# A change to a kernel

A Trainium2 kernel in raw Bass. Each change is traced through the code before it is run; then its result is given, and at the end why.

## The inputs

From the reference program:

~~~python
D_MODEL = 1024
BATCH = 1
SEQ = 256
DEPTH = 2
D_A = 512
CONV_WIDTH = 3
H_B = 4
DK_B = 128
DV_B = 128
D_BK = H_B * DK_B
D_BV = H_B * DV_B
HGRN_CHUNK = 16
G_C = 4
GC_CH = 128
D_C = G_C * GC_CH
SGU_CHUNK = 128
D_FF = 2816
N_EXPERTS = 8
TOP_K = 2
D_FF_EXPERT = 2816
N_DENSE = (DEPTH + 1) // 2
N_MOE = DEPTH // 2
N_IN = 3 * D_A + 2 * D_BK + 2 * D_BV + 2 * D_C + 3 * D_MODEL
EPS = 1e-6
LB_FLOOR = 1e-30
kernel_name = "hybrid_conv_hgrn2_gmlp_moe_adaln"
_drawn_inputs = setup_inputs
def setup_inputs(seed: int = 0) -> dict:
    key = jax.random.key(seed)
    ks = jax.random.split(key, 32)
    f32 = jnp.float32
    def nrm(k, shape, scale):
        return jax.random.normal(k, shape, f32) * scale
    return {
        "x": nrm(ks[0], (BATCH, SEQ, D_MODEL), 1.0),
        "c": nrm(ks[1], (BATCH, D_MODEL), 1.0),
        "ada_w": nrm(ks[2], (DEPTH, D_MODEL, 6 * D_MODEL), D_MODEL ** -0.5),
        "ada_b": nrm(ks[3], (DEPTH, 6 * D_MODEL), 0.02),
        "norm_mix_w": 1.0 + nrm(ks[4], (DEPTH, D_MODEL), 0.02),
        "norm_ffn_w": 1.0 + nrm(ks[5], (DEPTH, D_MODEL), 0.02),
        "w_in": nrm(ks[6], (DEPTH, D_MODEL, N_IN), D_MODEL ** -0.5),
        "conv_w": nrm(ks[7], (DEPTH, CONV_WIDTH, D_A), CONV_WIDTH ** -0.5),
        "hgrn_lb_logits": nrm(ks[8], (DEPTH, D_BK), 0.5),
        "hgrn_norm_w": 1.0 + nrm(ks[9], (DEPTH, D_BV), 0.02),
        "sgu_norm_w": 1.0 + nrm(ks[10], (DEPTH, D_C), 0.02),
        "sgu_w": nrm(ks[11], (DEPTH, G_C, SGU_CHUNK, SGU_CHUNK), SGU_CHUNK ** -0.5),
        "sgu_b": 1.0 + nrm(ks[12], (DEPTH, G_C, SGU_CHUNK), 0.1),
        "w_br_a": nrm(ks[13], (DEPTH, D_A, D_MODEL), D_A ** -0.5),
        "w_br_b": nrm(ks[14], (DEPTH, D_BV, D_MODEL), D_BV ** -0.5),
        "w_br_c": nrm(ks[15], (DEPTH, D_C, D_MODEL), D_C ** -0.5),
        "w_o": nrm(ks[16], (DEPTH, D_MODEL, D_MODEL), D_MODEL ** -0.5),
        "ffn_w1": nrm(ks[17], (N_DENSE, D_MODEL, D_FF), D_MODEL ** -0.5),
        "ffn_w3": nrm(ks[18], (N_DENSE, D_MODEL, D_FF), D_MODEL ** -0.5),
        "ffn_w2": nrm(ks[19], (N_DENSE, D_FF, D_MODEL), D_FF ** -0.5),
        "moe_router_w": nrm(ks[20], (N_MOE, D_MODEL, N_EXPERTS), D_MODEL ** -0.5),
        "moe_router_b": nrm(ks[21], (N_MOE, N_EXPERTS), 0.01),
        "moe_w1": nrm(ks[22], (N_MOE, N_EXPERTS, D_MODEL, D_FF_EXPERT), D_MODEL ** -0.5),
        "moe_w3": nrm(ks[23], (N_MOE, N_EXPERTS, D_MODEL, D_FF_EXPERT), D_MODEL ** -0.5),
        "moe_w2": nrm(ks[24], (N_MOE, N_EXPERTS, D_FF_EXPERT, D_MODEL), D_FF_EXPERT ** -0.5),
        "final_norm_w": 1.0 + nrm(ks[25], (D_MODEL,), 0.02),
    }
def setup_inputs(seed=0):
    import zlib
    import numpy as np
    out = dict(_drawn_inputs(seed))
    spreads = {}
    factors = {'hgrn_lb_logits': 3.821,
     'hgrn_norm_w': 14.009,
     'sgu_norm_w': 17.71,
     'moe_router_b': 33.455,
     'final_norm_w': 7.944,
     'norm_ffn_w': 3.29}
    for name, (base, spread) in spreads.items():
        noise = np.random.default_rng([zlib.crc32(name.encode()), seed]).standard_normal(out[name].shape)
        drawn = base * np.exp(spread * noise) if base else spread * noise
        out[name] = __import__('jax').numpy.asarray(drawn.astype(out[name].dtype))
    for name, factor in factors.items():
        out[name] = (out[name] * factor).astype(out[name].dtype)
    return out
~~~

## The kernel

This version passes the check below. Parts that the changes do not touch are left out, as marked.

~~~python
from contextlib import ExitStack
import concourse.bass as bass
from concourse import mybir
P = 128
F32 = mybir.dt.float32
F32R = mybir.dt.float32r
I32 = mybir.dt.int32
U32 = mybir.dt.uint32
U8 = mybir.dt.uint8
ALU = mybir.AluOpType
ACT = mybir.ActivationFunctionType
AX_X = mybir.AxisListType.X
T = 256
TT = T // P
D = 1024
KD = D // P
HB = 4
FF = 2816
NF = FF // P
NE = 8
# ... lines 21 to 23 left out
NLEV = 9
CAP = 128
JEX = -(-T // CAP) - 1
# ... lines 27 to 35 left out
HEAD_GROUPS = ["f", "q", "ab", "ac", "ah", "i", "v", "u", "g"]
# ... lines 37 to 48 left out
SPL = 6
AHEAD = SPL - 1
assert NPC % RAW == 0 and NPC % SPL == 0 and NPC % 3 == 0
NADA = 6 * DEPTH
# ... lines 53 to 60 stand in the diff
NORM_SUMS = [7, 6, 11]
LAST_ROWS = 3
# ... lines 63 to 72 left out
ROUTE_AT = [12, 18, 24, 32]
GATHER_AT = HID + 8
# ... lines 75 to 88 stand in the diff
                plan += [((l, "gate" + b, 2 * hh + tt), "A") for tt in range(TT)]
                plan += [((l, "y" + b, 2 * hh + tt), "D") for tt in range(TT)]
        plan += [((l, "wo", j), "D") for j in range(4)]
        if l == 0:
            plan += [(("ffn", j), "D") for j in range(NF)] + [(("mod", s), "D") for s in NORM_SUMS]
    plan += [(("xtok", j), "A") for j in range(3)] + [("logits", "D")]
    plan += [(("htok", j), "A") for j in range(4)] + [(("xtok", 3), "A"), ("rank", "D")]
    plan += [(("g2", j), "A") for j in range(2)]
    return plan
def event_plan():
    plan = []
    for l in range(DEPTH):
# ... lines 101 to 108 left out
        if l == 0:
            plan += [(("ada", FFN_ADA[0]), "D")]
            plan += [("down0", "D"), ("down1", "D")]
    plan += [("gather0", "tokens")]
    return plan
UNITS = unit_plan()
EVENTS = event_plan()
UNIT_AT = {k: n for n, (k, _) in enumerate(UNITS)}
EVENT_AT = {k: n for n, (k, _) in enumerate(EVENTS)}
# ... lines 118 to 124 stand in the diff
            signal[key] = ("used", used, used)
        elif kind in ("i", "v", "ffn", "gatea", "gateb", "gatec", "ya", "yb", "yc"):
            used += (2 if kind[0] == "y" else 4) if key[-1] % 2 == 0 else 0
            signal[key] = ("used", used, used)
        elif kind in HEAD_GROUPS or kind == "wo":
            used += (3, 1, 2, 2)[key[-1]] if kind == "wo" else 2
            signal[key] = ("used", used, used)
# ... lines 132 to 136 left out
SIGNAL, NSPLIT = unit_signals()
USED0 = NSPLIT
def dense_pieces():
# ... lines 140 to 145 left out
    for h in range(2):
        for piece in START:
            s, half, p = piece
# ... lines 149 to 153 left out
    for l in range(DEPTH):
        for g in HEAD_GROUPS:
            if l == 0 and g in START_GROUPS:
# ... lines 157 to 160 left out
                out += [("split", "w_in", l, q * 512, COLS[g] + 256 * j, 256) for j in range(2) for q in range(2)]
            if g == "f":
# ... lines 163 to 169 stand in the diff
        for b in BRANCHES:
            ada = section() if b != BRANCHES[0] else []
# ... lines 172 to 190 left out
RAW0 = len(PIECES)
SPLIT_POS = [pos for pos, p in enumerate(PIECES) if p[0] == "split"]
# ... lines 193 to 199 stand in the diff
FFN_END = SIGNAL["ffn", NF - 1][2]
FILL_FROM = FFN_END - 10
ZERO_AT = {SPLIT_POS[FILL_FROM + 2 * n]: b for n, b in enumerate(ZERO_BLOCKS)}
assert len(SPLIT_POS) == NSPLIT and len(ADA_POS) == NADA * KD - len(DIRECT)
def emptied(plan, upto, who):
    return sum(1 for _, w in plan[:upto + 1] if w == who)
def program(nc, x, c, ada_w, ada_b, norm_mix_w, norm_ffn_w, w_in, conv_w, lb_logits, hgrn_norm_w,
# ... lines 207 to 209 left out
    with ExitStack() as ctx:
        def sb(name, shape, dt=F32):
            return ctx.enter_context(nc.sbuf_tensor(name, shape, dt))
        def sem(name):
            return ctx.enter_context(nc.semaphore(name))
        psU = [ctx.enter_context(nc.psum_tensor(f"psU{i}", [P, 512], F32)) for i in range(4)]
        psA = [ctx.enter_context(nc.psum_tensor(f"psA{i}", [P, 512], F32)) for i in range(4)]
# ... lines 217 to 221 left out
        with ExitStack() as dense:
            hS = dense.enter_context(nc.sbuf_tensor("hS", [P, 2, KD, T], F32R))
            merged = dense.enter_context(nc.sbuf_tensor("merged", [P, KD, T], F32))
# ... lines 225 to 233 left out
        work = sb("work", [P, 10, 1024])
        sc = sb("sc", [P, 3, HB, P])
        masks = sb("masks", [P, NLEV - 1, P], U8)
        masks_back = sb("masks_back", [P, NLEV - 1, P], U8)
# ... lines 238 to 245 left out
        ones = sb("ones", [P, P])
        tri = sb("tri", [P, P])
        rstd = sb("rstd", [P, T])
        vst = sb("vst", [P, 8])
# ... lines 250 to 256 stand in the diff
        cur = sb("cur", [P, 8])
        slots = sb("slots", [P, CAP])
        items = sb("items", [P, MAXI + 1])
        itemi = sb("itemi", [P, MAXI + 1], I32)
        nitem = sb("nitem", [P, 1], I32)
# ... lines 262 to 266 left out
        stored = sb("stored", [P, 1])
# ... lines 268 to 272 left out
        FB, KB, QB, GB, QT, KT, ITOK, AB, AC, AH = (work[:, j, :] for j in range(10))
        VTOK, UB, GS, YB, OSQ, OSD = AB, AC, KB, FB, KT, QT
# ... lines 275 to 278 left out
        stackA = merged[:, 0, 0:P]
        stackB = merged[:, 1, 0:P]
# ... lines 281 to 287 stand in the diff
        scf = sc[:, :, :, :].rearrange("p a b c -> p (a b c)")
        gwT = scf[:, 0:T]
        sel = scf[:, 2 * T:2 * T + 4 * CAP].rearrange("p (a t s) -> p a t s", a=2, t=TT)
        ada1 = work[:, 9, :]
        scale_acc = work[:, 3, :]
        norm_acc = {s: merged[:, 4 * n:4 * n + 4, :].rearrange("p a b -> p (a b)") for n, s in enumerate(NORM_SUMS[:2])}
        factor = work[:, 3, 0:T].rearrange("p (t m) -> p t m", t=TT)
        g2bc = work[:, 7, :]
        g2col = work[:, 8, :]
        fwbc = adacc[:, :]
        xrow1 = work[:, 9, :]
        yg = work[:, 0:4, :]
# ... lines 300 to 308 left out
        s_sqsum = sem("squares_summed")
        s_dn = sem("down_first_bank_of_pair_ready")
# ... lines 311 to 318 stand in the diff
        s_rms = sem("row_roots_ready")
        s_rdiag = sem("row_factors_ready")
        s_pool = sem("pool_step")
        s_const = sem("constants_ready")
        s_unit = sem("unit_ready")
        s_uA = sem("act_unit_emptied")
# ... lines 325 to 327 left out
        s_eD = sem("dve_event_emptied")
        s_cact = sem("cact_ready")
# ... lines 330 to 336 left out
        s_v = sem("dve_step")
# ... lines 338 to 365 left out
        s_raw = [sem(f"piece{i}_loaded") for i in range(RAW)]
# ... lines 367 to 380 left out
        s_add = sem("scatter_added")
# ... lines 382 to 387 stand in the diff
        stacks = [
# ... lines 389 to 404 left out
        def _(sp):
            xr = x[0].rearrange("(t p) d -> p t d", p=P)
            sp.dma_start(xrow, xr).then_inc(s_x, 16)
# ... lines 408 to 411 left out
            def released(pos):
                use = PIECES[pos][0]
                if use == "split":
                    sp.wait_ge(s_lo, ordinal[pos] + 1)
                elif use[0] in ("ada", "start"):
                    sp.wait_ge(s_afree, ada_n[pos] + 1)
                else:
                    sp.wait_ge(s_mpc, use[1] + 1)
            for pos, (_, name, l, row, col, cols) in enumerate(PIECES):
# ... lines 421 to 423 left out
                src = tensors[name][l, row:row + k * P, col:col + cols].rearrange("(k p) n -> p k n", p=P)
                sp.dma_start(raw[:, pos % RAW, :].rearrange("p (k n) -> p k n", k=k), src) \
# ... lines 426 to 433 stand in the diff
                if pos == MORE_AT:
                    for dst, more in more_small:
                        sp.dma_start(dst, more).then_inc(s_more, 16)
                if pos in ZERO_AT:
                    sp.wait_ge(s_sc, 2)
                    table, row = ZERO_AT[pos]
                    sp.dma_start({"x": xrows, "y": yrows}[table][row:row + P, :], scf[:, 0:D]).then_inc(s_fill, 16)
# ... lines 441 to 451 left out
            def load_piece(n, k, src):
                slot = (RAW0 + n) % RAW
                if k < 4:
                    sp.dma_start(raw[:, slot, :].rearrange("p (k n) -> p k n", k=k), src).then_inc(s_raw[slot], 16)
                else:
                    for which in range(2):
                        half = raw[:, slot, :].rearrange("p (k w n) -> p k w n", k=2, w=2)[:, :, which, :]
# ... lines 459 to 487 left out
            for tt in range(TT):
                for o in FINAL[tt]:
                    done += 1
                    sp.wait_ge(s_fin, done)
                    sp.dma_start(out[0, tt * P:(tt + 1) * P, o], oacc[:, tt, o]).then_inc(s_out, 16)
            sp.wait_ge(s_out, 16 * done)
        @block.gpsimd
        def _(pool):
            step = 0
            def link(ins):
                nonlocal step
                step += 1
                ins.then_inc(s_pool, 1)
                pool.wait_ge(s_pool, step)
            pool.memset(ones[:, :], 1.0).then_inc(s_const, 1)
# ... lines 503 to 510 stand in the diff
            pool.iota(slots[:, :], pattern=[[1, CAP]], base=1, channel_multiplier=0,
                      allow_small_or_imprecise_dtypes=True).then_inc(s_const, 1)
            pool.iota(small[:, 8:16], pattern=[[1, NE]], base=0, channel_multiplier=0,
                      allow_small_or_imprecise_dtypes=True).then_inc(s_const, 1)
            pool.iota(ov[:, 0, :], pattern=[[0, JEX], [1, NE]], base=1, channel_multiplier=0,
# ... lines 516 to 522 stand in the diff
            pool.dma_start(yrows[YROWS - 1:YROWS, :], scf[0:1, 0:D]).then_inc(s_yst, 16)
            pool.memset(stored[:, :], 0.0).then_inc(s_ye, 1)
            pool.wait_ge(s_ev, EVENT_AT[("ada", 9)] + 1)
            pool.dma_start(fwbc, final_norm_w.rearrange("(a d) -> a d", a=1).to_broadcast([P, D])).then_inc(s_fw, 16)
            pool.wait_ge(s_idx, 1)
            pool.wait_ge(s_uA, emptied(UNITS, UNIT_AT[("htok", 3)], "A"))
# ... lines 529 to 552 left out
        def _(pe):
            units, events, pieces = [0], [0], [0]
            def open_unit(key):
                n = units[0]
                assert UNITS[n][0] == key, (key, UNITS[n])
                if n >= 4:
                    who = UNITS[n - 4][1]
                    pe.wait_ge(s_uA if who == "A" else s_uD, emptied(UNITS, n - 4, who))
                units[0] += 1
                return psU[n % 4]
            def open_event(key):
                n = events[0]
                assert EVENTS[n][0] == key, (key, EVENTS[n])
                if n >= 2:
                    who = EVENTS[n - 2][1]
                    pe.wait_ge(s_eA if who == "A" else s_eD, emptied(EVENTS, n - 2, who))
                events[0] += 1
                return psA[2 * (n % 2)], psA[2 * (n % 2) + 1]
# ... lines 571 to 626 left out
            def turn_merged(l, i, bank):
# ... lines 628 to 630 left out
                for m in range(2):
                    col = (2 * i + m) % 4 * P
                    for tt in range(TT):
                        row = merged[:, 4 * (i // 2) + 2 * tt:4 * (i // 2) + 2 * tt + 2, :].rearrange("p a b -> p (a b)")
# ... lines 635 to 656 left out
            def fill(bank, count):
                for _ in range(count):
                    mm(bank[:, 0:P], ident[:, :], ones[:, :], True, True)
# ... lines 660 to 670 left out
            def half_section(s, h):
                acc = ada1 if s else adacc
                bank = psA[2 * (EVENT_AT["half", h] % 2) + 1 - s]
                first = (s, h) not in [piece[:2] for piece in DIRECT]
                pe.wait_ge(s_afree, max(i for i, piece in enumerate(PRODUCTS) if piece[:2] == (s, h)) + 1)
                for m in range(4):
                    last = mm(bank[:, m * WIDE:(m + 1) * WIDE], acc[:, (4 * h + m) * P:(4 * h + m + 1) * P], ones[:, 0:WIDE],
                              first, m == 3)
                    first = False
                last.then_inc(s_half if s else s_ev, 1)
            def stream(bank, count):
                for _ in range(count):
                    mm(bank[:, 0:T], ones[:, :], sgub[:, 0, 0:2, :].rearrange("p g t -> p (g t)"), True, True)
            def row_factors(bank):
                pe.wait_ge(s_rdiag, 1)
                for tt in range(TT):
# ... lines 687 to 698 stand in the diff
                            if n == 0 and m == 0 and k % 2 == 0:
                                pe.wait_ge(s_hf, k // 2 + 1)
# ... lines 701 to 712 stand in the diff
                            if n == 0 and m == 0:
                                pe.wait_ge(s_h, kk + 1)
                            last = tile(banks[n][:, m * T:(m + 1) * T], w, 4 + kk, kk * 256 + m * P, False, kk == 3)
                    last.then_inc(s_used, 1)
# ... lines 717 to 722 stand in the diff
                for h in range(HB):
                    o = slice(h * P, (h + 1) * P)
                    if j == 0:
                        mm(banks[0][:, o], KB[:, h * T:h * T + P], QB[:, h * T:h * T + P], True, True)
                        last = mm(banks[1][:, o], KT[:, HB * P + h * P:HB * P + (h + 1) * P], QB[:, h * T + P:(h + 1) * T], True, True)
                    elif j < NLEV - 1:
                        last = mm(banks[0][:, o], KT[:, o], QT[:, o], True, True)
                    else:
                        last = mm(banks[0][:, o], KT[:, h * T:h * T + P], QT[:, h * T + P:(h + 1) * T], True, True)
                last.then_inc(s_ev, 1)
            def sgu_mix(l):
                pe.wait_ge(s_uD, emptied(UNITS, UNIT_AT[(l, "v", 1)], "D"))
# ... lines 735 to 741 left out
            def attend(l):
                pe.wait_ge(s_eD, emptied(EVENTS, EVENT_AT[(l, "lev", NLEV - 1)], "D"))
# ... lines 744 to 753 left out
            def head_stat(l):
                pe.wait_ge(s_osq, l + 1)
                banks = open_event((l, "ostat"))
                for j in range(2):
                    last = mm(banks[j][:, :], ones[:, :], OSQ[:, j * 512:(j + 1) * 512], True, True)
                last.then_inc(s_ev, 1)
            def mixer(l):
                if l == 0:
                    bank, _ = open_event((0, "norm1"))
                    open_event(("half", 0))
                    fill(bank, FILL_SCALE)
                    direct_piece(0)
# ... lines 766 to 773 stand in the diff
                def chunk(k):
                    pe.wait_ge(s_h, 2 * KD * l + k + 1)
# ... lines 776 to 781 stand in the diff
                    rows = g in ("i", "v")
                    run = project_rows(lambda j: (l, g, j), g == "i") if rows else \
                        project(lambda j: (l, g, j), chunk if g == "f" else None)
                    for j in run:
                        if lev < NLEV and (g, j) not in NO_LEVEL:
                            level(l, lev)
                            lev += 1
# ... lines 789 to 793 left out
                for n, b in enumerate(BRANCHES):
                    for hh in range(2):
                        half_rows([open_unit((l, "gate" + b, 2 * hh + tt)) for tt in range(TT)], 4, hS)
                        if (n, hh) == (2, 1):
                            scale, spare0 = open_event(("ada", 6 * l + 4))
# ... lines 799 to 829 left out
            def dense_ffn():
# ... lines 831 to 868 left out
                for j in range(4):
                    if j == 3:
                        stat, _ = open_event((1, "norm1"))
# ... lines 872 to 880 left out
                scale = open_unit(("mod", NORM_SUMS[0]))
# ... lines 882 to 915 left out
            def turn_rows(key, src, j):
                bank = open_unit((key, j))
                tt, half = j // 2, j % 2
# ... lines 919 to 966 left out
            def scatter(j):
                tt, half = j // 2, j % 2
# ... lines 969 to 1046 left out
        def _(act):
            step = [0]
            def link(ins):
                step[0] += 1
                ins.then_inc(s_a, 1)
                act.wait_ge(s_a, step[0])
            split_now = [0]
            def high_parts(upto):
                for n in range(split_now[0], min(upto, NSPLIT)):
# ... lines 1056 to 1059 left out
                    copy(split[:, n % SPL, 0, :], raw[:, pos % RAW, :]).then_inc(s_hi, 1)
                split_now[0] = max(split_now[0], min(upto, NSPLIT))
            def unit(key):
                kind, count, used = SIGNAL[key]
                upto = used + (3 if key in START_UNITS else AHEAD)
                if "gate" in str(key):
                    upto = used + 3
                elif key[0] == "ffn":
                    upto = used + 4
# ... lines 1069 to 1075 stand in the diff
                return psA[2 * (n % 2)], psA[2 * (n % 2) + 1]
            def copy(o, i):
                return act.activation(o, i, ACT.Copy)
            act.dma_start(stackC[0:KD, :], c.rearrange("b (r p) -> (b r) p", p=P)).then_inc(s_c, 16)
            for dst, src in stacks:
                act.dma_start(dst, src).then_inc(s_small, 16)
            act.wait_ge(s_const, 1)
            act.activation(early[:, 0:1], ones[:, 0:1], ACT.Sigmoid)
            act.activation(cact[:, :], unit("c")[:, 0:KD], ACT.Sigmoid).then_inc(s_cact, 1)
            for j in range(4):
                copy(xT[:, 2 * j:2 * j + 2, :].rearrange("p a b -> p (a b)"), unit(("x", j))[:, :]).then_inc(s_uA, 1)
            copy(vecs[:, :], unit(("vec", 0))[:, 0:NA_ROWS + NB_ROWS]).then_inc(s_uA, 1)
            act.wait_ge(s_x, 16)
            for tt in range(TT):
                link(act.activation(work[:, 7, :], xrow[:, tt, :], ACT.Square, accum_out=vst[:, tt:tt + 1]))
            act.wait_ge(s_lbsig, 1)
            act.activation(lbs[:, 1, 0, :], lbs[:, 1, 1, :], ACT.Sigmoid).then_inc(s_cact, 1)
            def std(o, i, n):
# ... lines 1094 to 1099 stand in the diff
                    high_parts(h)
                    act.wait_ge(s_eD, emptied(EVENTS, EVENT_AT["half", h], "D"))
                    for k in range(4 * h, 4 * h + 4):
                        act.wait_ge(s_xr, k + 1)
                        ins = act.activation(hS[:, 0, k, :] if h else merged[:, k, :], merged[:, k, :], ACT.Identity,
                                             bias=mod[:, 0, k:k + 1])
                        if k % 2:
                            ins.then_inc(s_hh if h else s_hf, 2 if h else 1)
                    for k in (0, 2) if h == 0 else ():
                        act.wait_ge(s_hf, k // 2 + 1)
                        copy(hS[:, 0, k:k + 2, :].rearrange("p a b -> p (a b)"),
                             merged[:, k:k + 2, :].rearrange("p a b -> p (a b)")).then_inc(s_hh, 2)
                high_parts(4)
            def norm(l, second):
                used = SIGNAL[l, "wo", 3][2] if second else FFN_END + NF if l else 0
# ... lines 1115 to 1127 left out
                bank, _ = event((l, "norm2" if second else "norm1"))
                std(rstd[:, :], bank[:, 0:T], D).then_inc(s_eA, 1)
                high_parts(used + (SPL if second else 4))
                for k in range(KD):
# ... lines 1132 to 1134 left out
                    dst = merged[:, k, :] if experts else hS[:, 0, k, :]
                    ins = act.activation(dst, merged[:, k, :], ACT.Identity, bias=mod[:, l, sh:sh + 1])
                    ins.then_inc(s_hh, 1)
            def half(buf, j):
                return buf[:, j * 512:(j + 1) * 512]
            def branch_high(l, n):
                act.wait_ge(s_y, 3 * l + n + 1)
                src = {"a": AH, "c": UB, "b": YB}[BRANCHES[n]]
                copy(yS[:, 0, :, :].rearrange("p a b -> p (a b)"), src).then_inc(s_yh, 1)
            def mixer(l):
# ... lines 1145 to 1148 left out
                for g in HEAD_GROUPS:
                    for j in range(2):
                        if g == "ah":
                            continue
# ... lines 1153 to 1159 stand in the diff
                            link(act.activation(sig[:, 2 + j, :], bank[:, :], ACT.Square, accum_out=vst[:, j:j + 1]))
                            std(vst[:, 2 + j:3 + j], vst[:, j:j + 1], 512).then_inc(s_vst, 1)
                        else:
                            if g == "u" and j == 0:
                                act.wait_ge(s_y, 3 * l + 1)
                            copy(half({"ab": AB, "ac": AC, "i": ITOK, "u": UB}[g], j), bank[:, :]).then_inc(s_uA, 1)
                        if (g, j) == ("u", 1):
                            branch_high(l, 0)
                        if (g, j) == ("ab", 1):
                            act.wait_ge(s_h, KD * (2 * l + 1))
                            for part in range(2):
                                copy(h_back[:, part, :, :], hS[:, part, :, T - 1:P - 1:-1]).then_inc(s_back, 1)
                        if (g, j) == ("g", 0):
                            banks = event((l, "ostat"))
                            std(half(OSD, 0), banks[0][:, :], P)
                            std(half(OSD, 1), banks[1][:, :], P).then_inc(s_eA, 1)
                        if (g, j) == ("u", 0):
                            banks = event((l, "o"))
                            act.activation(half(OSQ, 0), banks[0][:, :], ACT.Square)
                            act.activation(half(OSQ, 1), banks[1][:, :], ACT.Square).then_inc(s_osq, 1)
# ... lines 1180 to 1279 left out
            for tt in range(TT):
                act.wait_ge(s_add, 2 * tt + 2)
                act.activation(work[:, 8 + tt, :], oacc[:, tt, :], ACT.Square, accum_out=vst[:, tt:tt + 1]).then_inc(s_a, 1)
# ... lines 1283 to 1286 left out
        def _(dve):
            step = [0]
            def link(ins):
                step[0] += 1
                ins.then_inc(s_v, 1)
            def settle():
                dve.wait_ge(s_v, step[0])
            split_now = [0]
            def low_parts(upto):
                for n in range(split_now[0], min(upto, NSPLIT)):
                    dve.wait_ge(s_hi, n + 1)
                    TTN(split[:, n % SPL, 1, :], raw[:, SPLIT_POS[n] % RAW, :],
                        split[:, n % SPL, 0, :].bitcast(F32), ALU.subtract).then_inc(s_lo, 1)
                split_now[0] = max(split_now[0], min(upto, NSPLIT))
            def unit(key):
                kind, count, used = SIGNAL[key]
# ... lines 1303 to 1308 stand in the diff
                return psU[UNIT_AT[key] % 4]
            def lows_beside(key):
                low_parts(SIGNAL[key][2] + (2 if key in START_UNITS else AHEAD - 1))
            def unit_done(key):
                dve.wait_ge(s_uD, emptied(UNITS, UNIT_AT[key], "D"))
            def event(key):
                n = EVENT_AT[key]
                dve.wait_ge(s_ev, n + 1)
                return psA[2 * (n % 2)], psA[2 * (n % 2) + 1]
            TTN, TS, STT = dve.tensor_tensor, dve.tensor_scalar, dve.scalar_tensor_tensor
# ... lines 1319 to 1342 stand in the diff
            link(dve.memset(lbs[:, 0, 2, :], LB_FLOOR))
# ... lines 1344 to 1350 stand in the diff
                link(TS(lbs[:, 1, 2, :], lbs[:, 1, 0, :], LB_FLOOR, None, ALU.max))
                settle()
            def product(s, k):
# ... lines 1354 to 1357 left out
                if k == 0:
                    if s > 1 and s % 6 != 4 and s not in norm_acc:
                        last = [t for t in ADA_ORDER if t != 1 and t % 6 != 4 and t not in norm_acc]
                        last = last[last.index(s) - 1]
                        dve.wait_ge(*((s_unit, SIGNAL["mod", last][1]) if last in NORM_SUMS else
                                      (s_ev, EVENT_AT[("ada", last) if last else ("half", 1)] + 1)))
                    TS(acc, raw[:, pos % RAW, :], cact[:, 0:1], None, ALU.mult).then_inc(s_afree, 1)
                else:
                    dve.wait_ge(s_afree, n)
                    STT(acc, raw[:, pos % RAW, :], cact[:, k:k + 1], acc, ALU.mult, ALU.add).then_inc(s_afree, 1)
            def modulate(s):
                l, part = s // 6, s % 6
# ... lines 1370 to 1373 left out
                dst = mod[:, l, 8 * part:8 * part + 8]
# ... lines 1375 to 1411 left out
            def start_products(ns):
                for n in ns:
                    s, h, p = PRODUCTS[n]
                    pos = ADA_POS[n]
                    acc = (ada1 if s else adacc[:, :])[:, 512 * h:512 * (h + 1)]
                    dve.wait_ge(s_raw[pos % RAW], 16 * (pos // RAW + 1))
                    for kk in range(2):
                        src, by = raw[:, pos % RAW, 512 * kk:512 * (kk + 1)], cact[:, 2 * p + kk:2 * p + kk + 1]
                        if (p, kk) == (0, 0):
                            link(TS(acc, src, by, None, ALU.mult))
                        elif kk == 0:
                            dve.wait_ge(s_afree, n)
                            link(STT(acc, src, by, acc, ALU.mult, ALU.add))
                        else:
                            settle()
                            STT(acc, src, by, acc, ALU.mult, ALU.add).then_inc(s_afree, 1)
            def modulate_half(s, h):
# ... lines 1429 to 1433 left out
                dst = mod[:, 0, 8 * s + 4 * h:8 * s + 4 * h + 4]
                sums = bank[:, 0:4 * WIDE].rearrange("p (m r) -> p m r", r=WIDE)[:, :, 0]
                TTN(dst, sums, vecs[:, ADA_B + 8 * s + 4 * h:ADA_B + 8 * s + 4 * h + 4], ALU.add).then_inc(s_v if s else s_eD, 1)
                if s:
# ... lines 1438 to 1440 left out
                    STT(wm[:, 0, 0, 4 * h:4 * h + 4], dst, 1.0, vecs[:, w:w + 4], ALU.add, ALU.mult).then_inc(s_mod, 1)
            def start_chunks(h, ks):
                dve.wait_ge(s_mod, h + 1)
                for k in ks:
                    STT(merged[:, k, :], xT[:, k, :], wm[:, 0, 0, k:k + 1], rstd[:, :], ALU.mult,
                        ALU.mult).then_inc(s_xr, 1)
            def start_norm():
                start_products(range(2))
                dve.wait_ge(s_uA, 5)
                TTN(lbs[:, 1, 1, :], vecs[:, LB_ROW + HB:LB_ROW + 2 * HB], vecs[:, LB_ROW:LB_ROW + HB],
                    ALU.subtract).then_inc(s_lbsig, 1)
# ... lines 1452 to 1454 left out
                settle()
# ... lines 1456 to 1469 stand in the diff
                low_parts(1)
                for k in range(4, KD):
                    norm_low(0, 0, k)
                low_parts(3)
                for k in (0, 2):
                    dve.wait_ge(s_hh, k + 2)
                    TTN(hS[:, 1, k:k + 2, :].rearrange("p a b -> p (a b)"), merged[:, k:k + 2, :].rearrange("p a b -> p (a b)"),
                        hS[:, 0, k:k + 2, :].rearrange("p a b -> p (a b)").bitcast(F32), ALU.subtract).then_inc(s_h, 2)
            def norm_low(l, second, k):
# ... lines 1479 to 1481 left out
                STT(hS[:, 1, k, :], merged[:, k, :], mod[:, l, sh:sh + 1], hS[:, 0, k, :].bitcast(F32),
                    ALU.add, ALU.subtract).then_inc(s_h, 1)
            def half(buf, j):
                return buf[:, j * 512:(j + 1) * 512]
            def prepare(l, j):
                h = 2 ** (j - 1)
                F, G, q, k, qt, kt = (b.rearrange("p (n c h) -> p n c h", c=2, h=h) for b in (FB, GB, QB, KB, QT, KT))
                if j > 1:
                    dve.wait_ge(s_ev, EVENT_AT[(l, "lev", j - 1)] + 1)
# ... lines 1491 to 1496 left out
                for tt in range(TT):
# ... lines 1498 to 1505 left out
                    ins = TTN(qp[:, :, :, 1, :], q4[:, :, tt, :, 1, :], f4[:, :, tt, :, 1, :], ALU.mult)
# ... lines 1507 to 1519 left out
            def keep_scores(l, j):
# ... lines 1521 to 1528 left out
                if j == NLEV - 1:
                    ins = dve.tensor_copy(sc[:, 2, :, :].rearrange("p h t -> p (h t)"), banks[0][:, :])
                else:
                    for tt in range(TT):
                        m = (masks_back if tt else masks)[:, j:j + 1, :].to_broadcast([P, HB, P])
                        ins = dve.copy_predicated(sc[:, 1, :, ::-1] if tt and j else sc[:, tt, :, :], m,
                                                  banks[tt if j == 0 else 0][:, :].rearrange("p (h t) -> p h t", h=HB))
                ins.then_inc(s_eD, 1)
            def gated(l, g, j, dst):
                bank = unit((l, g, j))
                dve.wait_ge(s_sig, SIG0[l] + {"q": 0, "g": 2}[g] + j + 1)
                TTN(half(dst, j), sig[:, j, :], bank[:, :], ALU.mult).then_inc(s_uD, 1)
            SIG0 = [0, 4 + NF]
            def turn_gating():
                for l in range(DEPTH):
                    bank = unit(("wt", l))
                    for g in range(HB):
                        ins = TTN(wT[:, l, g, :], bank[:, g * P:(g + 1) * P], tri[:, :], ALU.mult)
                    ins.then_inc(s_uD, 1)
            def mixer(l):
                if l:
                    norm(l, 0)
                    modulate(DOWN_ADA[0])
                    for k in range(4):
                        product(6 * l + 2, k)
                        if k % 2 == 0:
                            low_parts(SIGNAL[l, "f", 0][2] + 3 + k // 2)
                else:
                    start_norm()
                    low_parts(4)
                settle()
                link(dve.memset(GB, 1.0))
# ... lines 1561 to 1567 stand in the diff
                settle()
                link(dve.tensor_copy(KT[:, HB * P:2 * HB * P].rearrange("p (a t) -> p a t", a=HB),
                                     KB.rearrange("p (a t) -> p a t", a=HB)[:, :, T - 1:P - 1:-1]))
# ... lines 1571 to 1574 left out
                if l == 0:
                    turn_gating()
                    low_parts(8)
# ... lines 1578 to 1584 stand in the diff
                    bank = unit((l, "ah", j))
                    dve.wait_ge(s_uA, emptied(UNITS, UNIT_AT[(l, "ac", j)], "A"))
                    TTN(half(AC, j), half(AC, j), bank[:, :], ALU.mult).then_inc(s_uD, 1)
# ... lines 1588 to 1625 left out
                for g in range(HB):
                    w = BV + SNW + HB * l + g
                    ins = STT(YB[:, g * T:(g + 1) * T].rearrange("p (n t) -> p n t", n=TT),
# ... lines 1629 to 1668 left out
                for h in range(HB):
                    w = BV + HNW + HB * l + h
                    o = slice(h * T, (h + 1) * T)
                    ins = STT(YB[:, o], YB[:, o], vecs[:, w:w + 1], GS[:, o], ALU.mult, ALU.mult)
# ... lines 1673 to 1709 left out
                for j in range(4):
                    bank = unit((l, "wo", j))
                    for m in range(2):
                        ch = 2 * j + m
                        ins = STT(xT[:, ch, :], bank[:, m * T:(m + 1) * T], mod[:, l, 16 + ch:17 + ch], xT[:, ch, :],
# ... lines 1715 to 1751 left out
            for e in range(2):
                for m in range(4):
# ... lines 1754 to 1759 left out
                    ins = STT(xT[:, ch, :], banks[m // 2][:, (m % 2) * T:(m % 2 + 1) * T],
# ... lines 1761 to 1778 left out
            for ch in range(KD):
                ins = TS(g2col[:, ch * P:(ch + 1) * P], ones[:, :], mod[:, 1, 40 + ch:41 + ch], None, ALU.mult)
# ... lines 1781 to 1787 left out
            SEL, LG, ONE, TWO, GATE, POS, IDX, TMP, CNT = 0, 1, 2, 3, 4, 5, 6, 7, 11
# ... lines 1789 to 1812 left out
            for tt in range(TT):
                if tt == 0:
                    dve.wait_ge(s_yst, 16)
                ins = TS(sel[:, 0, tt, :], slots[:, :], route[:, POS, tt * NE:tt * NE + 1], None, ALU.is_equal)
# ... lines 1817 to 1825 left out
            while shift < NO:
                dst = 0 if src else 1
# ... lines 1828 to 1842 left out
            def row_numbers():
# ... lines 1844 to 1851 left out
                base = [chunk[:, j:j + 1, :].to_broadcast([P, TT, NE]) for j in range(JEX + 1)]
# ... lines 1853 to 1969 left out
def kernel(**inputs):
# ... lines 1971 to 1976 left out
    for name in _INS:
        a = _np.ascontiguousarray(inputs[name])
        arrays[f"in_{name}_dram"] = a
        args.append(nc.dram_tensor(f"in_{name}_dram", a.shape, _mybir.dt.from_np(a.dtype), kind="ExternalInput").ap())
# ... lines 1981 to 1984 left out
~~~

## The check

Each version is built for the chip and then run in the instruction-level simulator with its race detector on. The run must end, and the outputs must be finite and agree with the reference within bounds. A version can fail by a data race, a semaphore race, a deadlock, NaN or inf, wrong values, a read of memory that it has not written, or a refusal by the build. The simulator fills memory that was never written with NaN and refuses most reads of bytes that still belong to an earlier tile. The race detector takes semaphore waits and drains, with what follows from them, as order. Queue order serves between TensorE's matmuls and transposes, except in the row-tile case below; on another engine it does not order a compute instruction's write after an earlier compute instruction's read, whatever the distance. It also counts as data races, when nothing orders them, two engines on one PSUM bank and 32-partition quadrant, reads included; two matmuls from different row tiles of one tiling mode into one bank and quadrant; and two Pool instructions in which different Q7 cores both read or both write the same 16 partitions, the cores being counted from each operand's start partition. A wait on an engine's compute instruction covers its earlier compute instructions. Most reads of SBUF or PSUM bytes last written under another tensor's name are refused, padding included.

## Change 1, to the kernel above

~~~diff
--- before.py
+++ after.py
@@ -53,8 +53,10 @@
 START = [(s, h, p) for h in range(2) for s in (1, 0) for p in range(4)]
 DIRECT = [(1, 0, 2), (0, 0, 2)]
 PRODUCTS = [piece for piece in START if piece not in DIRECT]
-START_GROUPS = HEAD_GROUPS[:2]
+START_GROUPS = HEAD_GROUPS[:3]
 START_UNITS = [(0, g, j) for g in START_GROUPS for j in range(2)]
+EVENT_UNITS = START_UNITS[:2]
+WHOLES = (0, 1, 2, 6, 4, 5)
 ADA_ORDER = [0, 1, 2, 3, 4, 5, 6, 7, 11, 8, 9, 10]
 FFN_ADA = [5, 6, 7]
 DOWN_ADA = [11]
@@ -75,14 +77,14 @@
 FINAL = [[slice(0, D)], [slice(0, D // 2), slice(D // 2, D)]]
 LAST_TURN = 2
 FILL_NORM, FILL_LOGITS = 6, 2
-FILL_X, FILL_SCALE, FILL_SUM, FILL_SHIFT, FILL_CHUNK = 6, 5, 4, 3, 6
-FILL_LOWER = 11
+FILL_X, FILL_SCALE, FILL_SUM, FILL_SHIFT, FILL_CHUNK = 6, 5, 4, 3, 4
 def unit_plan():
     plan = [("c", "D")] + [(("x", j), "A") for j in range(4)] + [(("vec", 0), "A")]
     for l in range(DEPTH):
         for g in HEAD_GROUPS:
-            plan += [((l, g, j), "A" if g in ("f", "ab", "ac", "i", "u") else "D") for j in range(2)]
-            if l == 0 and g == "q":
+            plan += [((l, g, j), "A" if g in ("f", "ab", "ac", "i", "u") else "D") for j in range(2)
+                     if (l, g, j) not in EVENT_UNITS]
+            if l == 0 and g == START_GROUPS[-1]:
                 plan += [(("wt", 0), "D"), (("wt", 1), "D")]
         for b in BRANCHES:
             for hh in range(2):
@@ -118,7 +120,9 @@
 def unit_signals():
     used = direct = 0
     signal = {}
-    for key, _ in UNITS:
+    keys = [key for key, _ in UNITS]
+    first = keys.index(START_UNITS[2])
+    for key in keys[:first] + EVENT_UNITS + keys[first:]:
         kind = key[1] if len(key) == 3 and isinstance(key, tuple) else key[0]
         if kind in START_GROUPS and key[0] == 0:
             used += 1
@@ -163,7 +167,7 @@
                 two = section()
             if g == "f" and l:
                 out += two[:4]
-            if g == "ab" and l == 0:
+            if g == "ac" and l == 0:
                 out[-2:] = two[:2] + out[-2:] + two[2:4]
             if g == "u":
                 out += two[4:]
@@ -193,7 +197,8 @@
 ADA_POS = [pos for pos, p in enumerate(PIECES) if p[0][0] in ("ada", "start")]
 MOD_POS = [pos for pos, p in enumerate(PIECES) if p[0][0] == "mod"]
 START_ADA = len(PRODUCTS)
-WHOLE_AT = {len(START) // 2 - 1 + (0, 2, 4, 6)[n]: [n] for n in range(4)}
+WHOLE_AT = {len(START) // 2 - 1: [0], len(START) // 2 + 1: [1], len(START) // 2 + 3: [2], len(START) // 2 + 5: [3],
+            len(START) - 1: [4, 5]}
 WIDE = 64
 MORE_AT = len(START) + 3
 ADA_DONE = {s: START_ADA + KD * n for n, s in enumerate(s for s in ADA_ORDER if s != 1)}
@@ -250,7 +255,6 @@
         early = sb("early", [P, 4])
         eps = sb("eps", [P, 1])
         small = sb("small", [P, 16])
-        iotas = sb("iotas", [P, 2, P], I32)
         rtw = sb("rtw", [P, KD, NE])
         rtb = sb("rtb", [P, NE])
         route = sb("route", [P, 12, 2 * NE])
@@ -281,7 +285,8 @@
         stackC = merged[:, 2, 0:P]
         wrow = AC.rearrange("p (l g s) -> p l g s", l=DEPTH, g=HB)
         def whole(n):
-            return work[:, (0, 1, 2, 6)[n], :]
+            return work[:, WHOLES[n], :]
+        levels = [work[:, 3, :], merged[:, 4:KD, :].rearrange("p a b -> p (a b)")]
         htok = work[:, 0:2, :]
         oacc = work[:, 4:6, :]
         ye = work[:, 6, :]
@@ -311,8 +316,10 @@
         s_dx = sem("down_first_bank_of_pair_added")
         s_afree = sem("ada_products")
         s_mpc = sem("mod_piece_used")
-        s_whole = [sem(f"whole_piece_{n}_loaded") for n in range(4)]
-        s_rows = sem("rows_free")
+        s_whole = [sem(f"whole_piece_{n}_loaded") for n in range(len(START_UNITS))]
+        s_tri = sem("level_triangles_ready")
+        s_masks = sem("level_masks_ready")
+        s_f0 = sem("first_f_unit_emptied")
         s_half = sem("half_section_summed")
         s_hf = sem("first_chunks_ready")
         s_c = sem("condition_loaded")
@@ -382,6 +389,8 @@
         s_gate = sem("last_gates_turned")
         s_ye = sem("expert_rows_ready")
         s_yfirst = sem("expert_first_half_ready")
+        def f_bank(j):
+            return psA[2 * (EVENT_AT["half", 0] % 2) + j]
         def accumulator(s):
             return scale_acc if s % 6 == 4 else norm_acc.get(s, adacc[:, :])
         block = ctx.enter_context(nc.Block())
@@ -426,8 +435,6 @@
                     .then_inc(s_raw[pos % RAW], 16)
                 if pos in WHOLE_AT:
                     for n in WHOLE_AT[pos]:
-                        if n == 0:
-                            sp.wait_ge(s_rows, 1)
                         src = w_in[0, 0:512, COLS[START_GROUPS[n // 2]] + 256 * (n % 2):COLS[START_GROUPS[n // 2]] + 256 * (n % 2 + 1)]
                         sp.dma_start(whole(n).rearrange("p (k n) -> p k n", k=4), src.rearrange("(k p) n -> p k n", p=P)) \
                             .then_inc(s_whole[n], 16)
@@ -503,8 +510,6 @@
             link(pool.memset(ident[:, :], 0.0))
             pool.affine_select(out=ident[:, :], in_=ident[:, :], compare_op=ALU.not_equal, fill=1.0, base=0,
                                pattern=[[-1, P]], channel_multiplier=1).then_inc(s_const, 1)
-            pool.iota(iotas[:, 0, :], pattern=[[0, P]], base=0, channel_multiplier=1).then_inc(s_const, 1)
-            pool.iota(iotas[:, 1, :], pattern=[[1, P]], base=0, channel_multiplier=0).then_inc(s_const, 1)
             link(pool.memset(tri[:, :], 1.0))
             pool.affine_select(out=tri[:, :], in_=tri[:, :], compare_op=ALU.is_ge, fill=0.0, base=0,
                                pattern=[[1, P]], channel_multiplier=-1).then_inc(s_const, 1)
@@ -516,7 +521,21 @@
                       allow_small_or_imprecise_dtypes=True).then_inc(s_const, 1)
             pool.iota(ov[:, 1, :], pattern=[[CAP, JEX], [0, NE]], base=CAP, channel_multiplier=0,
                       allow_small_or_imprecise_dtypes=True).then_inc(s_const, 1)
+            pool.wait_ge(s_cact, 1)
+            for back in range(2):
+                link(pool.memset(levels[back], 0.0))
+            for j in range(1, NLEV - 1):
+                h = 2 ** (j - 1)
+                n = P // (2 * h)
+                grid = ones[:, 0:n * h].rearrange("p (n h) -> p n h", h=h)
+                for back in range(2):
+                    part = levels[back][:, j * P:(j + 1) * P].rearrange("p (n c h) -> p n c h", c=2, h=h)[:, :, 1 - back, :]
+                    link(pool.affine_select(out=part, in_=grid, compare_op=ALU.is_ge, fill=0.0, base=-back * h,
+                                            pattern=[[-2 * h, n], [0, h]], channel_multiplier=1))
+                    link(pool.affine_select(out=part, in_=part, compare_op=ALU.is_ge, fill=0.0, base=back * h + h - 1,
+                                            pattern=[[2 * h, n], [0, h]], channel_multiplier=-1))
             pool.memset(sc[:, :, :, :], 0.0).then_inc(s_sc, 1)
+            pool.tensor_tensor(stored[:, :], ones[:, 0:1], ones[:, 0:1], ALU.add).then_inc(s_tri, 1)
             pool.wait_ge(s_ev, EVENT_AT[(0, "o")] + 1)
             pool.memset(sc[:, :, :, :], 0.0).then_inc(s_sc, 1)
             pool.wait_ge(s_fill, 16 * len(ZERO_BLOCKS))
@@ -687,12 +706,11 @@
                     last = mm(bank[:, tt * P:(tt + 1) * P], factor[:, tt, :], ident[:, :], tt == 0, tt == TT - 1)
                 last.then_inc(s_ev, 1)
             def start_units():
-                keys = [(0, g, j) for g in START_GROUPS for j in range(2)]
-                banks = []
-                for n, key in enumerate(keys):
-                    banks.append(open_unit(key))
-                    if n == 0:
-                        fill(banks[0], FILL_CHUNK)
+                open_event(("half", 1))
+                banks = [f_bank(j) for j in range(2)] + [open_unit(key) for key in START_UNITS[2:]]
+                fill(banks[2], FILL_CHUNK)
+                pe.wait_ge(s_eD, emptied(EVENTS, EVENT_AT["half", 0], "D"))
+                for n in range(len(START_UNITS)):
                     pe.wait_ge(s_whole[n], 16)
                     for m in range(2):
                         for k in range(4):
@@ -701,12 +719,10 @@
                             mm(banks[n][:, m * T:(m + 1) * T], whole(n)[:, k * 256 + m * P:k * 256 + (m + 1) * P],
                                merged[:, k, :], m == 0 and k == 0, False)
                     if n == 2:
-                        open_event(("half", 1))
                         half_section(1, 1)
-                half_section(0, 1)
-                pe.wait_ge(s_eD, emptied(EVENTS, EVENT_AT["half", 0], "D"))
-                fill(psA[2 * (EVENT_AT["half", 0] % 2)], FILL_LOWER)
-                for n, key in enumerate(keys):
+                    if n == 4:
+                        half_section(0, 1)
+                for n in range(len(START_UNITS)):
                     w = next_split()
                     for m in range(2):
                         for kk in range(4):
@@ -717,6 +733,8 @@
             def level(l, j):
                 if j == 0:
                     pe.wait_ge(s_uD, emptied(UNITS, UNIT_AT[(l, "q", 1)], "D"))
+                    if l == 0:
+                        pe.wait_ge(s_f0, 2)
                 else:
                     pe.wait_ge(s_qk, l * (NLEV - 1) + j)
                 banks = open_event((l, "lev", j))
@@ -766,8 +784,8 @@
                     fill(bank, FILL_SUM)
                     half_section(1, 0)
                     fill(bank, FILL_SHIFT)
+                    row_factors(bank)
                     direct_piece(1)
-                    row_factors(bank)
                     half_section(0, 0)
                     start_units()
                     pe.wait_ge(s_h, KD)
@@ -776,6 +794,9 @@
                 lev = 0
                 if l == 0:
                     turn_gating()
+                    for lev in range(2):
+                        level(l, lev)
+                    lev = 2
                 for g in HEAD_GROUPS:
                     if l == 0 and g in START_GROUPS:
                         continue
@@ -1069,7 +1090,7 @@
                 if used:
                     high_parts(upto)
                 act.wait_ge(s_used if kind == "used" else s_unit, count)
-                return psU[UNIT_AT[key] % 4]
+                return f_bank(key[2]) if key in EVENT_UNITS else psU[UNIT_AT[key] % 4]
             def event(key):
                 n = EVENT_AT[key]
                 act.wait_ge(s_ev, n + 1)
@@ -1094,6 +1115,9 @@
                 return act.activation(o, i, ACT.Sqrt, scale=1.0 / n, bias=eps[:, :])
             def start_norm():
                 std(vst[:, 2:4], vst[:, 0:2], D).then_inc(s_rms, 1)
+                act.wait_ge(s_tri, 1)
+                for back, dst in ((0, masks), (1, masks_back)):
+                    copy(dst[:, 1:NLEV - 1, :].rearrange("p j t -> p (j t)"), levels[back][:, P:1024]).then_inc(s_masks, 1)
                 bank, _ = event((0, "norm1"))
                 copy(rstd[:, :], bank[:, 0:T]).then_inc(s_eA, 1)
                 for h in range(2):
@@ -1153,7 +1177,7 @@
                         bank = unit((l, g, j))
                         if g == "f":
                             act.activation(half(FB, j), bank[:, :], ACT.Sigmoid)
-                            act.activation(half(KB, j), bank[:, :], ACT.Sigmoid, scale=-1.0).then_inc(s_uA, 1)
+                            act.activation(half(KB, j), bank[:, :], ACT.Sigmoid, scale=-1.0).then_inc(s_uA if l else s_f0, 1)
                         elif g in ("q", "g"):
                             act.activation(sig[:, j, :], bank[:, :], ACT.Sigmoid).then_inc(s_sig, 1)
                         elif g == "v":
@@ -1303,6 +1327,8 @@
                 upto = used + (2 if key in START_UNITS else AHEAD - 1)
                 if kind == "used" and key[1] in ("ya", "yb", "yc"):
                     upto = used + 3
+                if key[0] == "wt":
+                    upto = used + 2
                 if used:
                     low_parts(upto)
                 dve.wait_ge(s_used if kind == "used" else s_unit, count)
@@ -1319,24 +1345,9 @@
             BV = NA_ROWS
             link(dve.memset(eps[:, :], EPS))
             link(dve.memset(items[:, :], 0.0))
-            dve.wait_ge(s_const, 9)
-            xor = work[:, 0, 0:P].bitcast(I32)
-            above, below = work[:, 1, 0:P], work[:, 1, P:2 * P]
-            link(TTN(xor, iotas[:, 0, :], iotas[:, 1, :], ALU.bitwise_xor))
-            link(TTN(above, iotas[:, 1, :], iotas[:, 0, :], ALU.is_gt))
-            link(TTN(below, iotas[:, 0, :], iotas[:, 1, :], ALU.is_gt))
-            settle()
-            for j in range(8):
-                link(STT(work[:, 2, j * P:(j + 1) * P], xor, float(2 ** j), above, ALU.is_ge, ALU.mult))
-                link(STT(work[:, 3, j * P:(j + 1) * P], xor, float(2 ** j), below, ALU.is_ge, ALU.mult))
+            dve.wait_ge(s_const, 7)
             link(dve.tensor_copy(masks[:, 0, :], ident[:, :]))
             link(dve.tensor_copy(masks_back[:, 0, :], ident[:, ::-1]))
-            settle()
-            for row, dst in ((2, masks), (3, masks_back)):
-                ins = TTN(dst[:, 1:8, :].rearrange("p j t -> p (j t)"), work[:, row, 0:7 * P], work[:, row, P:8 * P], ALU.subtract)
-                if row == 2:
-                    link(ins)
-            ins.then_inc(s_rows, 1)
             dve.wait_ge(s_cact, 1)
             TTN(cact[:, :], cact[:, :], unit("c")[:, 0:KD], ALU.mult).then_inc(s_uD, 1)
             link(dve.memset(lbs[:, 0, 1, :], 1.0))
@@ -1344,7 +1355,6 @@
             unit_done("c")
             def lower_bounds():
                 dve.wait_ge(s_cact, 2)
-                dve.wait_ge(s_rows, 1)
                 link(TS(lbs[:, 1, 0, :], lbs[:, 1, 0, :], 0.0, 1.0, ALU.max, ALU.min))
                 settle()
                 link(TS(lbs[:, 1, 1, :], lbs[:, 1, 0, :], -1.0, 1.0, ALU.mult, ALU.add))
@@ -1456,14 +1466,15 @@
                 link(TS(factor[:, 0, :], ones[:, :], vst[:, 4:5], None, ALU.mult))
                 settle()
                 TS(factor[:, 1, :], ones[:, :], vst[:, 5:6], None, ALU.mult).then_inc(s_rdiag, 1)
-                start_products([5])
                 modulate_half(1, 0)
                 dve.wait_ge(s_eA, emptied(EVENTS, EVENT_AT[(0, "norm1")], "A"))
                 start_chunks(0, range(2))
+                start_products([5])
+                start_chunks(0, range(2, 4))
                 modulate_half(0, 0)
-                start_chunks(0, range(2, 4))
                 lower_bounds()
                 start_products(range(6, 14))
+                dve.wait_ge(s_masks, 2)
                 modulate_half(1, 1)
                 start_chunks(1, range(4, 8))
                 modulate_half(0, 1)
@@ -1561,7 +1572,10 @@
                 for h in range(HB):
                     if h % 2 == 0:
                         lows_beside((l, "f", h // 2))
-                    dve.wait_ge(s_uA, emptied(UNITS, UNIT_AT[(l, "f", h // 2)], "A"))
+                    if l:
+                        dve.wait_ge(s_uA, emptied(UNITS, UNIT_AT[(l, "f", h // 2)], "A"))
+                    else:
+                        dve.wait_ge(s_f0, h // 2 + 1)
                     o = slice(h * T, (h + 1) * T)
                     link(TS(FB[:, o], FB[:, o], lbs[:, l, 1, h:h + 1], lbs[:, l, 2, h:h + 1], ALU.mult, ALU.add))
                     link(TS(KB[:, o], KB[:, o], lbs[:, l, 1, h:h + 1], None, ALU.mult))
@@ -1578,7 +1592,10 @@
                     for k in range(4):
                         product(2, k)
                 for j in range(3):
-                    lows_beside((l, ("ab", "ab", "ac")[j], j % 2))
+                    if l == 0 and j == 1:
+                        low_parts(SIGNAL[l, "ab", 1][2] + AHEAD - 1)
+                    else:
+                        lows_beside((l, ("ab", "ab", "ac")[j], j % 2))
                     keep_scores(l, j)
                     prepare(l, j + 2)
                 for j in range(2):
~~~

### Trace

1. The hunks in the diff's order.
 - Plan constants: `START_GROUPS` grows to f, q, ab; `EVENT_UNITS` is the two layer-0 f units; `WHOLES=(0,1,2,6,4,5)`.
 - `FILL_CHUNK` becomes 4 and `FILL_LOWER` goes; `unit_plan` drops layer-0 f and puts the wt units after ab.
 - `unit_signals` re-inserts the f units for counting; a piece splice moves from "ab" to "ac".
 - `WHOLE_AT` covers six loads; `iotas` is deleted.
 - `whole` uses `WHOLES`; `levels` is `work[:, 3, :]` and `merged[:, 4:KD, :]`.
 - Semaphores: `s_rows` goes; `s_tri`, `s_masks`, `s_f0` come; `f_bank` names psA banks.
 - SP loses its `s_rows` wait.
 - Pool loses two iotas and builds the level triangles.
 - PE: `start_units` puts f into psA; `level` waits `s_f0`; `direct_piece(1)` follows `row_factors`; two levels run early.
 - ACT: `unit` returns `f_bank`; it copies the masks; f increments `s_f0` in layer 0.
 - DVE: low-part limits change, mask arithmetic goes, `start_norm` is reordered, and `s_masks` and `s_f0` waits are added.

2. Unit list. Layer 0 now opens c, x0..x3, vec, q0, q1, ab0, ab1, wt0, wt1 as n = 0..11. q0 is n=6 in psU2, q1 psU3, ab0 psU0, ab1 psU1. wt0 (n=10) waits for q0 and wt1 for q1, both emptied by DVE, whose gating precedes `turn_gating()`. `keys.index(START_UNITS[2])` is q0's position, so the used counts run f0, f1, q0, q1, ab0, ab1 = 1..6, the order of PE's second loop. `UNIT_AT[(0,"f",..)]` no longer exists; the printed read of it in `mixer` is guarded by `if l`. Closed.

3. `s_const`. The printed increments that remain are ones, ident, tri, slots, small and two ov iotas: seven. DVE waits 7 in place of 9, matching the two removed iotas.

4. f in psA. Can an f matmul hit a bank that DVE still reads for half 0? PE runs `pe.wait_ge(s_eD, emptied(EVENTS, EVENT_AT["half", 0], "D"))` before the first matmul, and the s=0 `modulate_half`, the later of the two, raises `s_eD`. Half 1 is the next event on the other pair, as `open_event(("half", 1))` waits two events back. Level 0 returns to the f pair, and `pe.wait_ge(s_f0, 2)` holds it until ACT's second sigmoid on f1. Closed by that wait.

5. Reordered start. `PRODUCTS` indexes (0,0,3) as 5; `half_section(1,0)` needs `s_afree` 3 and `half_section(0,0)` needs 6. DVE does `modulate_half(1, 0)`, waits for ACT's rstd copy, writes chunks 0 and 1, then does product 5. The rstd copy needs `row_factors`, which PE now issues before `direct_piece(1)` and `half_section(0, 0)`, so it needs neither product 5 nor half 0. No cycle on the printed lines.

6. Whole pieces in rows 4 and 5, loaded after piece position 15. PE's first loop reads them; QT and KT (rows 4 and 5) are written by DVE only after `s_f0`, which follows ACT's wait on the first `s_used`, in PE's second loop. The Trainium skill's TensorE page states that matmuls complete in program order, so all first-loop reads have finished. The earlier owner of rows 4 and 5, if any, is in omitted lines; that point stays open.

7. Triangle values. For j=1, h=1, n=64: forward writes columns with c=1 in `levels[0][:, 128:256]`, keeping p-2n >= 0 and 2n-p >= 0, so row 2n maps to column 2n+1. That matches a level-1 pair (even row, odd column). For j=7, h=64, n=1: rows 0..63, columns 64..127. For the backward case c=0 and rows 2hn+h to 2hn+2h-1 are kept. The values agree with the removed xor construction. Pool works within its own partitions, each step is linked, and `ones` was written before. Its operands are all SBUF.

8. Who else uses `levels[1]`? It is merged rows 4..7. `start_chunks(1, range(4, 8))` writes them after `dve.wait_ge(s_masks, 2)`, which follows both ACT copies. The stacks occupy merged rows 0..2. Closed by that wait.

9. Who else uses `levels[0]`, row 3? GB's memset comes after `start_norm`, hence after `s_masks`. But `factor = work[:, 3, 0:T].rearrange(...)` is unchanged: `factor[:, 0, :]` is columns 0..127 of row 3 and `factor[:, 1, :]` is columns 128..255. Level j=1 sits in columns 128..255. Is the factor write ordered against the mask build and read?

10. ACT's order is `std(vst[:, 2:4], ...)` with `s_rms`, then `act.wait_ge(s_tri, 1)`, then `copy(dst[:, 1:NLEV - 1, :]..., levels[back][:, P:1024])`, then `event((0, "norm1"))`. The forward copy therefore reads columns 128..1023 of row 3. DVE's order is `link(TS(factor[:, 0, :], ...))`, `settle()`, `TS(factor[:, 1, :], ...).then_inc(s_rdiag, 1)`, and only after products 6..13 the line `dve.wait_ge(s_masks, 2)`.

11. Could an omitted wait before the factor writes close it? `s_tri` and `s_masks` are new names, and the diff adds no wait on them before `factor`. `s_rms` is raised by an ACT instruction ahead of the copy, so it does not cover the copy. `s_sc` could at most cover Pool. ACT's next signal after the copies, `s_eA` for norm1, needs PE's `row_factors`, which waits for `s_rdiag`, raised by the factor write itself; waiting on it earlier would be a deadlock.

12. In the other direction, does the factor write precede ACT's read by order? After its `std` ACT waits only `s_tri` before the copy; Pool reaches `s_tri` after `pool.wait_ge(s_cact, 1)` and its own links, and waits nothing from `start_norm`. So DVE's write to columns 128..255 and ACT's read of them are unordered both ways. Pool's `memset(levels[0], 0.0)` and its j=1 selects likewise have no printed order with the factor writes or with PE's read of `factor[:, tt, :]`. The three engines have separate instruction streams that synchronize only through semaphores, by the Trainium skill's architecture page.

13. Remaining places. ACT's copies produce U8 from fp32 zeros and ones, and masks level 0 still comes from `ident` on DVE. The early `level(0, 1)` waits `s_qk` 1, supplied by DVE's prepare step; the preceding wt units have been issued. The net buffer change is a removal, so space is no issue.

14. Ranking. The row-3 overlap is certain on the printed lines: no semaphore chain links DVE's `factor[:, 1, :]` write with ACT's mask copy. Wrong mask bits or wrong row factors would be only a consequence of the timing, while the race detector reports the pair whichever comes first. The forecast is a data race on row 3 of `work`, met during the start norm.

Verdict before the run: it fails with a data race (chance of passing: 4 in 100).

### Result

The version failed with a data race.

~~~text
RaceCondition: Single-core race (core 0)
WRITE(work) without proper synchronization with prior op WRITE(work) which is Pool instruction #15, but this WRITE is only synchronized with Pool instructions through #14.
Prior Instruction I-1838 :  PL Memset wait:S[cact_ready]>=1 out=[dt.float32@work_set+3072:[[10240, 128], [1, 1024]]] mode=Const constant=0  update:S[pool_step]++1
Current Instruction I-9719 : DVE TensorScalarPtr wait:S[dve_step]>=12 out=[dt.float32@work_set+3072:[[10240, 128], [1, 128]]] in=[dt.float32@ones_set:[[128, 128], [1, 128]], dt.float32@vst_set+4:[[8, 128], [1, 1]]] op0=AluOpType.mult reverse0=False op1=AluOpType.bypass reverse1=False apply_transpose=False is_tensor_scalar_addr=False is_scalar_tensor_tensor=False is_tensor_tensor_scan=False negate_second_output=False  update:S[dve_step]++1
~~~

## Trying a fix

Steps 9 to 12 found this fault. Byte offset 3072 of `work_set`, fp32 row 3, is both Pool's `memset(levels[0], 0.0)`, #15, and DVE's `factor[:, 0, :]`. The factors need another row; row 7 likely suffices, its squares preceding `s_rms`.

~~~diff
--- before.py
+++ after.py
@@ -297,5 +297,5 @@
         scale_acc = work[:, 3, :]
         norm_acc = {s: merged[:, 4 * n:4 * n + 4, :].rearrange("p a b -> p (a b)") for n, s in enumerate(NORM_SUMS[:2])}
-        factor = work[:, 3, 0:T].rearrange("p (t m) -> p t m", t=TT)
+        factor = work[:, 7, 0:T].rearrange("p (t m) -> p t m", t=TT)
         g2bc = work[:, 7, :]
         g2col = work[:, 8, :]
~~~

Row 3 then belongs to the triangles until both mask copies are counted by `s_masks`. On row 7, ACT's squares precede `s_rms`, which DVE likely awaits before computing the factors, and PE's factor reads precede the matmuls that release the ab copy. The new risk is a left-out owner of row 7. Rows 4 and 5, whose earlier use is also left out, and the moved levels could still hide a second fault; these weigh moderately. Chance of passing: 77 in 100.

The patched version passed the check.

The run confirms that moving `factor` cures the overlap and adds no wait; nothing of the change is given up. It was not run on a chip. That DVE awaits `s_rms` before the factors, and that row 7 has no other owner then, were guesses at left-out lines, and the pass bears them out only for the simulator. "Byte offset 3072" is false: the offset counts fp32 elements, 3 × 1024.

## Why change 1 failed

The rule is the check's: where two engines access the same bytes and at least one of them writes, waits or drains, with what follows from them, must order the two accesses. Before the change DVE itself built the row-3 tables, and its later settled steps came before `factor`.

A chip could be harmed (not run): the Trainium skill's architecture page calls unsynchronised access to the same memory a real hazard. `factor[:, 1, :]` can overwrite the level-1 triangle before ACT copies it, or Pool can overwrite row factors before PE reads them.

The trace in hindsight. Steps 9 to 12 decided it.

Step 14 names another pair than the run reported: DVE's `factor[:, 1, :]` write against ACT's mask copy is a real second overlap, but the message names Pool's memset and `factor[:, 0, :]`, which step 12 held as "likewise". The patched version removes both by the same move.

The numbers recount: seven constants, `s_afree` 3 and 6, units 0..11, the triangle ranges.

Step 6's doubt about rows 4 and 5, and step 11's about an omitted wait, rested on left-out lines. The message settles step 11 for Pool #15; the patched version's pass clears step 6 for the simulator.

To carry over. When a change builds tables in a scratch row on another engine, list every existing alias of that row, by name and column range. For each access through an alias that shares bytes with the tables, where one side writes, find the waits or drains that order it against the new writer and reader, or give one side other bytes.
